# A change to a kernel

A Trainium2 kernel in raw Bass for eight cores. Each change is traced through the code before it is run; then its result is given, and at the end why.

## The inputs

From the reference program:

~~~python
D_MODEL = 1024
BATCH = 2
SEQ = 8192
DEPTH = 2
DEC_BATCH = 16
DEC_SEQ = 2048
PAST_LEN = 128
POOL_WIDTH = D_MODEL
N_POOL_GROUPS = 4
POOL_GROUP = POOL_WIDTH // N_POOL_GROUPS
POOL_WINDOWS = (2, 4, 8, 16)
CONV_WIDTH = D_MODEL
CONV_K = 3
IN_COLS = POOL_WIDTH + 3 * CONV_WIDTH + 2 * D_MODEL
FFN_HIDDEN = ((8 * D_MODEL // 3 + 255) // 256) * 256
EPS = 1e-6
kernel_name = "hybrid_pool_shortconv_encoder"
def setup_inputs(seed: int = 0) -> dict:
    key = jax.random.key(seed)
    ks = jax.random.split(key, 16)
    f32 = jnp.float32
    x_prompt = jax.random.normal(ks[0], (BATCH, SEQ, D_MODEL), f32)
    x_sample = jax.random.normal(ks[1], (DEC_BATCH, DEC_SEQ, D_MODEL), f32)
    w_in = jax.random.normal(ks[2], (DEPTH, D_MODEL, IN_COLS), f32) * D_MODEL ** -0.5
    pool_w = jax.random.normal(ks[3], (DEPTH, N_POOL_GROUPS, POOL_GROUP, POOL_GROUP), f32) * POOL_GROUP ** -0.5
    pool_scale = 1.0 + 0.1 * jax.random.normal(ks[4], (DEPTH, POOL_WIDTH), f32)
    conv_w = jax.random.normal(ks[5], (DEPTH, CONV_K, CONV_WIDTH), f32) * CONV_K ** -0.5
    w_out = jax.random.normal(ks[6], (DEPTH, D_MODEL, D_MODEL), f32) * D_MODEL ** -0.5
    w_ffn_gate = jax.random.normal(ks[7], (DEPTH, D_MODEL, FFN_HIDDEN), f32) * D_MODEL ** -0.5
    w_ffn_up = jax.random.normal(ks[8], (DEPTH, D_MODEL, FFN_HIDDEN), f32) * D_MODEL ** -0.5
    w_ffn_down = jax.random.normal(ks[9], (DEPTH, FFN_HIDDEN, D_MODEL), f32) * FFN_HIDDEN ** -0.5
    g_pre_mix = 1.0 + 0.05 * jax.random.normal(ks[10], (DEPTH, D_MODEL), f32)
    g_post_mix = 1.0 + 0.05 * jax.random.normal(ks[11], (DEPTH, D_MODEL), f32)
    g_pre_ffn = 1.0 + 0.05 * jax.random.normal(ks[12], (DEPTH, D_MODEL), f32)
    g_post_ffn = 1.0 + 0.05 * jax.random.normal(ks[13], (DEPTH, D_MODEL), f32)
    return {"x_prompt": x_prompt, "x_sample": x_sample, "w_in": w_in, "pool_w": pool_w,
            "pool_scale": pool_scale, "conv_w": conv_w, "w_out": w_out, "w_ffn_gate": w_ffn_gate,
            "w_ffn_up": w_ffn_up, "w_ffn_down": w_ffn_down, "g_pre_mix": g_pre_mix,
            "g_post_mix": g_post_mix, "g_pre_ffn": g_pre_ffn, "g_post_ffn": g_post_ffn}
~~~

## The kernel

This version passes the check below. Parts that the changes do not touch are left out, as marked.

~~~python
import collections
import contextlib
import numpy as np
import concourse.bass as bass
import concourse.mybir as mybir
from concourse.bass_utils import run_bass_kernel_spmd
F32 = mybir.dt.float32
F16 = mybir.dt.float16
BF16 = mybir.dt.bfloat16
AF = mybir.ActivationFunctionType
ALU = mybir.AluOpType
AX = mybir.AxisListType
NCORES = 8
D = 1024
KC = 8
JC = 22
DEPTH = 2
SEQ_S = 2048
HB = 26
WMAX = 768
WB = HB + WMAX + 8
NS = 8
NBMAX = 6
WIN = (2, 4, 8, 16)
EPS = 1e-6
ROWS_IN = (2 * SEQ_S + SEQ_S + 64, 2 * SEQ_S + SEQ_S + 32)
ROWS_OUT = (ROWS_IN[1], 3 * SEQ_S)
NCONST = 64 + 64 + 64 + 2
COL_SCALE, COL_TAP = 0, 8
COL_EDGE_S, COL_EDGE_P, COL_MASK = 64, 128, 192
SEC_POOL, SEC_B, SEC_C, SEC_V, SEC_GA, SEC_GB = 0, 1, 2, 3, 4, 5
IN_UNITS = ((SEC_V, SEC_C), (SEC_GB, SEC_B), (SEC_POOL, SEC_GA))
U, CV, TA, GB = 0, 1, 2, 3
# ... lines 34 to 54 left out
TILES = all_tiles()
N = len(TILES)
def blocks(width):
    return [(a, min(128, width - a)) for a in range(0, width, 128)]
FOLD_TILES = (2, 3, 4, 5)
def unit_size(kind, i):
    return 1024 if kind[0] == "d" and i == 5 else 2048
def unit_place(kind, i):
    return {"in": 0, "gu": 24, "out": 0, "d0": 4, "d1": 10}[kind] + i
def keep_tile(l, kind, i):
    return l * N // 2 + (1, 2, 2, 3, 3, 4)[(unit_place(kind, i) + (0 if kind in ("in", "gu") else 46)) % 6]
def all_units():
    out = []
    for n in range(-1, N):
        if n + 1 < N:
            out += [("in", n + 1, i) for i in range(24)]
        if n >= 0:
            out += [("gu", n, j) for j in range(JC)]
        if n + 1 < N:
            out += [("out", n + 1, i) for i in range(4)]
        if n >= 0:
            out += [("d0", n, i) for i in range(6)] + [("d1", n, i) for i in range(6)]
    return out
class Count:
    def __init__(self, seen):
        self.n = 0
        self.at_event = {}
        self.seen = seen
        self.sem = None
    def tick(self, event, by=1):
        self.n += by
        self.at_event[event] = self.n
        return by
    def also(self, event):
        self.at_event[event] = self.n
    def at(self, event):
        return self.seen.get(event, 1)
def build_once(seen):
    nc = bass.Bass("TRN2", target_bir_lowering=False)
    xin = nc.dram_tensor("xin", [ROWS_IN[0], D], F32, kind="ExternalInput").ap()
    cst = nc.dram_tensor("cst", [DEPTH, 128, NCONST], F32, kind="ExternalInput").ap()
    gains = nc.dram_tensor("gains", [DEPTH, 4, 128, D], F32, kind="ExternalInput").ap()
    w_in = nc.dram_tensor("w_in", [DEPTH, 24, 2, 128, 1024], F32, kind="ExternalInput").ap()
    w_pt = nc.dram_tensor("w_pt", [DEPTH, 4, 128, 2048], F32, kind="ExternalInput").ap()
    w_pw = nc.dram_tensor("w_pw", [DEPTH, 4, 128, 512], F32, kind="ExternalInput").ap()
    w_out = nc.dram_tensor("w_out", [DEPTH, 4, 128, 2048], F32, kind="ExternalInput").ap()
    w_gu = nc.dram_tensor("w_gu", [DEPTH, JC, 128, 2048], F32, kind="ExternalInput").ap()
    w_d = nc.dram_tensor("w_d", [DEPTH, 2, 6, 128, 2048], F32, kind="ExternalInput").ap()
    yout = nc.dram_tensor("yout", [ROWS_OUT[1], D], F32, kind="ExternalOutput").ap()
    x1 = nc.dram_tensor("x1", [ROWS_OUT[0], D], F32).ap()
    xmid = nc.dram_tensor("xmid", [DEPTH, ROWS_OUT[0], D], F32).ap()
    w_f16 = nc.dram_tensor("w_f16", [DEPTH, 46, 128, 2048], F16).ap()
    w_bf16 = nc.dram_tensor("w_bf16", [DEPTH, 16, 128, 2048], BF16).ap()
# ... lines 108 to 110 left out
    om_order, ht_order, xr_order = [], [], []
    def count(n, kind):
        return len(blocks(TILES[n].w if kind == "h" else TILES[n].fw))
    for n in (0, 1):
        ht_order += [("h", n, b) for b in range(count(n, "h"))]
    for n in range(-1, N + 1):
        if 1 <= n:
            om_order += [("d", n - 1, b) for b in range(count(n - 1, "d"))]
            xr_order += [("d", n - 1, b) for b in range(count(n - 1, "d"))]
        if 0 <= n < N - 2:
            ht_order += [("h", n + 2, b) for b in range(count(n + 2, "h"))]
        if n + 1 < N:
            om_order += [("out", n + 1, b) for b in range(count(n + 1, "out"))]
            xr_order += [("out", n + 1, b) for b in range(count(n + 1, "out"))]
            ht_order += [("f", n + 1, b) for b in range(count(n + 1, "f"))]
    om_no = {x: i for i, x in enumerate(om_order)}
    ht_no = {x: i for i, x in enumerate(ht_order)}
    xr_no = {x: i for i, x in enumerate(xr_order)}
    names = ["pe_done", "act_done", "dve_done", "pool_done", "consts"]
    names += [f"slot_loaded{i}" for i in range(NS)] + [f"{k}{i}" for k in ("fold_loaded", "fold_stored") for i in range(2)]
    names += [f"slot_stored{i}" for i in range(NS)]
    names += [f"{k}{b}" for k in ("xs_loaded", "h_turned", "f_turned") for b in range(NBMAX)]
    names += [f"gains_loaded{i}" for i in range(4)]
    names += [f"{k}{b}" for k in ("xr_loaded", "om_stored") for b in range(3)]
    sig = {n: Count(seen.get(n, {})) for n in names}
    group_order = seen.get("group_order", [])
    new_group_order = []
    pair_no = seen.get("pair_no", {})
    new_pair_no = {}
    with contextlib.ExitStack() as es:
        def sb(name, shape, dt):
            return es.enter_context(nc.sbuf_tensor(name, shape, dt))
        h_t = sb("h_t", [128, KC, WMAX], F16)
        f_t = sb("f_t", [128, KC, WMAX], F16)
        m_t = sb("m_t", [128, KC, WMAX], BF16)
        hid = sb("hid", [128, JC, WMAX], BF16)
# ... lines 147 to 161 left out
        mhalf = sb("mhalf", [128, 1], F32)
        first_sum = sb("first_sum", [128, 2], F32)
        pairs = [es.enter_context(nc.psum_tensor(f"pair{i}", [128, 1024], F32)) for i in range(4)]
        for n in names:
            sig[n].sem = es.enter_context(nc.semaphore(n))
        pe_done, act_done, dve_done, pool_done, consts = (sig[n] for n in names[:5])
        gains_loaded = [sig[f"gains_loaded{i}"] for i in range(4)]
        slot_stored = [sig[f"slot_stored{i}"] for i in range(NS)]
        slot_loaded = [sig[f"slot_loaded{i}"] for i in range(NS)]
        fold_loaded, fold_stored = ([sig[f"{k}{i}"] for i in range(2)] for k in ("fold_loaded", "fold_stored"))
        xs_loaded, h_turned, f_turned = ([sig[f"{k}{b}"] for b in range(NBMAX)]
                                         for k in ("xs_loaded", "h_turned", "f_turned"))
        xr_loaded, om_stored = ([sig[f"{k}{b}"] for b in range(3)] for k in ("xr_loaded", "om_stored"))
        def kept(l, kind, i, nel=None):
            nel = nel or unit_size(kind, i)
            return (w_f16 if kind in ("in", "gu") else w_bf16)[l, unit_place(kind, i)][:, 0:nel]
        o1 = hid[:, 0:8, :].rearrange("p a b -> p (a b)").bitcast(F32).rearrange("p (a b) -> p a b", a=NBMAX)
        def in_slot(s, kind, nel):
            return (slot16(s) if kind in ("in", "gu") else slots[s])[:, 0:nel]
        def slot16(i):
            return slots[i][:, :].bitcast(F16)
        def halves(ap, w):
            return ap[:, :].rearrange("p (a b) -> p a b", a=2)[:, :, 0:w // 2]
        def flat(ap, w):
            return ap.rearrange("p (a b) -> p a b", a=2)
        def pair_of(event):
            return pairs[pair_no.get(event, 0)]
        def col0(t):
            return HB + t.in_off
        def from16(n, kind, i):
            return n > keep_tile(TILES[n].layer, kind, i)
        def keeps(n, kind, i):
            return n == keep_tile(TILES[n].layer, kind, i)
        def x_buf(n, b):
            return xs[b % 2] if n > 0 else (xs + xr + om)[b]
        def scratch(q):
            j = 8 * (q % 2) if q < 4 else 14
            both = hid[:, j:j + 8, :].rearrange("p a b -> p (a b)").bitcast(F16)
            return both[:, 0:2048], both[:, 2048:2560], both[:, 2560:4608]
        def tensor_program(e):
            def open_pair(event):
                k = len(new_group_order)
                new_group_order.append(event)
                new_pair_no[event] = k % 4
                if k >= 4 and group_order:
                    before = group_order[k - 4]
                    if before[0] in ("V", "gb", "u", "ga", "g", "fold"):
                        e.wait_ge(act_done.sem, act_done.at(("read", before)))
                    if before[0] in ("C", "B", "out", "up", "d0", "d1"):
                        e.wait_ge(dve_done.sem, dve_done.at(("read", before)))
                return pairs[k % 4]
            def unit(kind, n, i):
                u = unit_no[(kind, n, i)]
                e.wait_ge(slot_loaded[u % NS].sem, slot_loaded[u % NS].at(u))
                return u % NS
            def used(kind, n, i):
                pe_done.also(("used", unit_no[(kind, n, i)]))
            def project(event, w, rhs, width):
                p = open_pair(event)
                hw = width // 2
                for k in range(KC):
                    for a in range(2):
                        i = e.matmul(p[:, a * 512:a * 512 + hw], lhsT=w[:, k * 128:k * 128 + 128],
                                     rhs=rhs[:, k, a * hw:a * hw + hw], start=(k == 0), stop=(k == KC - 1))
                i.then_inc(pe_done.sem, pe_done.tick(event))
            def fold(q):
                e.wait_ge(fold_loaded[q % 2].sem, fold_loaded[q % 2].at(q))
                for hf in range(2):
                    p = open_pair(("fold", q, hf))
                    for i4 in range(4):
                        for uc in range(2):
                            k = hf * 4 + i4
                            i = e.matmul(p[:, i4 * 256:i4 * 256 + 256],
                                         lhsT=scratch(q)[0][:, uc * 1024 + k * 128:uc * 1024 + k * 128 + 128],
                                         rhs=scratch(q)[1][:, uc * 256:uc * 256 + 256],
                                         start=(uc == 0), stop=(uc == 1))
                    i.then_inc(pe_done.sem, pe_done.tick(("fold", q, hf)))
            def down(kind, n):
                bl = blocks(TILES[n].fw)
                ps = []
                for us in ((0,), (1,), (2,), (3, 4, 5)):
                    for u in us:
                        unit(kind, n, u)
                    for b, (a, nr) in enumerate(bl):
# ... lines 246 to 252 left out
                        if us[-1] == 5:
                            i.then_inc(pe_done.sem, pe_done.tick((kind, n, "block", b)))
                    if us[-1] < 5:
                        i.then_inc(pe_done.sem, pe_done.tick((kind, n, "part", us[0])))
                    for u in us:
                        used(kind, n, u)
            fold(0)
            fold(1)
            def mixer(n):
                t = TILES[n]
                for b in range(len(blocks(t.w))):
                    e.wait_ge(h_turned[b].sem, h_turned[b].at(n))
                for c in range(KC):
                    for i, names2 in enumerate((("V", "C"), ("gb", "B"), ("u", "ga"))):
                        s = unit("in", n, 3 * c + i)
                        for a in range(2):
                            project((names2[a], n, c), slot16(s)[:, a * 1024:a * 1024 + 1024], h_t, t.w)
                        used("in", n, 3 * c + i)
                    if n == 0 and c < 2:
                        fold(c + 2)
                    if n in FOLD_TILES and c == 3:
                        fold(4 + n - FOLD_TILES[0])
            def gate_up(n):
                t = TILES[n]
                for b in range(len(blocks(t.fw))):
                    e.wait_ge(f_turned[b].sem, f_turned[b].at(n))
                for j in range(JC):
                    s = unit("gu", n, j)
                    project(("g", n, j), slot16(s)[:, 0:1024], f_t, t.fw)
                    project(("up", n, j), slot16(s)[:, 1024:2048], f_t, t.fw)
                    used("gu", n, j)
            def mixer_out(n):
                e.wait_ge(pool_done.sem, pool_done.at(("m", n, KC - 1)))
                for b, (a, nr) in enumerate(blocks(TILES[n].fw)):
                    p = open_pair(("out", n, b))
                    for k in range(KC):
# ... lines 289 to 291 left out
                        for hf in range(2):
                            i = e.matmul(p[0:nr, hf * 512:hf * 512 + 512], lhsT=m_t[:, k, a:a + nr],
                                         rhs=slots[s][:, (k % 2) * 1024 + hf * 512:(k % 2) * 1024 + hf * 512 + 512],
                                         start=(k == 0), stop=(k == KC - 1))
                    i.then_inc(pe_done.sem, pe_done.tick(("out", n, b)))
                for i in range(4):
                    used("out", n, i)
            for n in range(-1, N):
# ... lines 300 to 305 left out
                if n >= 0:
                    e.wait_ge(dve_done.sem, dve_done.at(("hid", n, JC - 1)))
                    down("d0", n)
                    down("d1", n)
        def scalar_program(e):
            e.preload_act_table_set("silu_and_others")
            squares = []
            def square_sum(src, nr, kind, b, event):
                k = len(squares)
                squares.append(event)
                if k >= 1:
                    e.wait_ge(act_done.sem, act_done.at(squares[k - 1]))
                e.activation(out=junk[0:nr, 0:src.shape[-1]], in_=src, func=AF.Square,
                             accum_out=ssq[0:nr, kind, b:b + 1]).then_inc(act_done.sem, act_done.tick(event))
            def norm1_squares(n, b):
                nr = blocks(TILES[n].w)[b][1]
                e.wait_ge(xs_loaded[b].sem, xs_loaded[b].at(n))
                if n > 0:
                    e.wait_ge(pool_done.sem, pool_done.at(("r", 0, n - 1, b)))
                square_sum(x_buf(n, b)[0:nr, :], nr, 0, b, ("ss", 0, n, b))
            def mid_squares(n, b):
                nr = blocks(TILES[n].fw)[b][1]
                e.wait_ge(dve_done.sem, dve_done.at(("xm", n, b)))
                square_sum(om[om_no[("out", n, b)] % 3][0:nr, :], nr, 2, b, ("ss", 2, n, b))
            for l in range(DEPTH):
                e.wait_ge(consts.sem, 32)
            def fold_copy(q):
                for hf in range(2):
                    e.wait_ge(pe_done.sem, pe_done.at(("fold", q, hf)))
                    if q >= 2:
                        e.wait_ge(fold_stored[q % 2].sem, fold_stored[q % 2].at(q - 2))
                    e.activation(out=scratch(q)[2][:, hf * 1024:hf * 1024 + 1024], in_=pair_of(("fold", q, hf))[:, :],
                                 func=AF.Copy).then_inc(act_done.sem, act_done.tick(("read", ("fold", q, hf))))
            def keep_weights(kind, n, i):
                if keeps(n, kind, i):
                    u = unit_no[(kind, n, i)]
                    s = u % NS
                    e.wait_ge(slot_loaded[s].sem, slot_loaded[s].at(u))
                    e.dma_start(out=kept(TILES[n].layer, kind, i), in_=in_slot(s, kind, unit_size(kind, i))).then_inc(
                        slot_stored[s].sem, slot_stored[s].tick(u, 16))
            for b in range(len(blocks(TILES[0].w))):
                norm1_squares(0, b)
            fold_copy(0)
            fold_copy(1)
            def mixer(n):
                t = TILES[n]
                for c in range(KC):
                    buf = mix[c % 2]
                    e.wait_ge(pool_done.sem, pool_done.at(("histin", n, c)))
                    for what, kind in (("V", CV), ("gb", GB), ("u", U), ("ga", TA)):
                        dst = flat(buf[:, kind, HB:HB + t.w], t.w)
                        src = halves(pair_of((what, n, c)), t.w)
                        e.wait_ge(pe_done.sem, pe_done.at((what, n, c)))
                        if what == "V":
                            i = e.activation(out=dst, in_=src, func=AF.Copy)
                        elif what == "u":
                            i = e.activation(out=dst, in_=src, func=AF.Copy, scale=cs[t.layer][:, COL_SCALE + c:COL_SCALE + c + 1])
                        else:
                            i = e.activation(out=dst, in_=src, func=AF.Tanh, scale=0.5)
                        i.then_inc(act_done.sem, act_done.tick(("read", (what, n, c))))
                    for i in range(3):
                        keep_weights("in", n, 3 * c + i)
                    if n == 0 and c < 2:
                        fold_copy(c + 2)
                    if n in FOLD_TILES and c == 3:
                        fold_copy(4 + n - FOLD_TILES[0])
                    if n == 0 and c >= 5:
                        norm1_squares(1, c - 5)
            def gate_up(n):
                t = TILES[n]
                for j in range(JC):
                    e.wait_ge(pe_done.sem, pe_done.at(("g", n, j)))
                    if j >= 4:
                        e.wait_ge(dve_done.sem, dve_done.at(("hid", n, j - 4)))
                    elif n + 1 < N and j % 2 == 0:
                        e.wait_ge(pool_done.sem, pool_done.at(("m", n + 1, 6 + j // 2)))
                    e.activation(out=flat(tmp[j % 4][:, 0:t.fw], t.fw), in_=halves(pair_of(("g", n, j)), t.fw),
                                 func=AF.Silu).then_inc(act_done.sem, act_done.tick(("read", ("g", n, j))))
                    keep_weights("gu", n, j)
                    if n + 2 < N and j % 3 == 1 and j // 3 < count(n + 2, "h"):
                        norm1_squares(n + 2, j // 3)
            def mixer_out(n):
                for i in range(4):
                    keep_weights("out", n, i)
                bl = blocks(TILES[n].fw)
                for b, (a, nr) in enumerate(bl):
                    e.wait_ge(pe_done.sem, pe_done.at(("out", n, b)))
                    square_sum(pair_of(("out", n, b))[0:nr, :], nr, 1, b, ("ss", 1, n, b))
                    if b >= 2:
                        mid_squares(n, b - 2)
                for b in range(len(bl) - 2, len(bl)):
                    mid_squares(n, b)
            def down(half, n):
                for i in range(6):
                    keep_weights(f"d{half}", n, i)
                for b, (a, nr) in enumerate(blocks(TILES[n].fw)):
                    e.wait_ge(dve_done.sem, dve_done.at((f"o{half}", n, b)))
                    square_sum((o0, o1)[half][0:nr, b, :], nr, 3 + half, b, ("ss", 3 + half, n, b))
# ... lines 404 to 416 left out
        def vector_program(e):
            def step(ins, event):
                ins.then_inc(dve_done.sem, dve_done.tick(event))
            def own(event):
                e.wait_ge(dve_done.sem, dve_done.at(event))
            def stt(out, in0, scalar, in1, op0, op1):
                return e.scalar_tensor_tensor(out=out, in0=in0, scalar=scalar, in1=in1, op0=op0, op1=op1)
            def tt(out, in0, in1, op):
                return e.tensor_tensor(out=out, in0=in0, in1=in1, op=op)
            def scaled_by_r(kind, src, nr, b, gain, event):
                k = ht_no[event]
                if k >= 3:
                    was = ht_order[k - 3]
                    turned = (h_turned if was[0] == "h" else f_turned)[was[2]]
                    e.wait_ge(turned.sem, turned.at(was[1]))
                e.wait_ge(pool_done.sem, pool_done.at(("r", kind, event[1], b)))
                step(stt(ht[k % 3][0:nr, :], src, rst[0:nr, kind, b:b + 1], gain[0:nr, :], ALU.mult, ALU.mult), event)
            def norm1(n, b):
                t = TILES[n]
                nr = blocks(t.w)[b][1]
                if b == 0:
                    e.wait_ge(gains_loaded[0].sem, gains_loaded[0].at(t.layer))
                e.wait_ge(xs_loaded[b].sem, xs_loaded[b].at(n))
                scaled_by_r(0, x_buf(n, b)[0:nr, :], nr, b, g_pre[0], ("h", n, b))
            def norm2(n, b):
                t = TILES[n]
                nr = blocks(t.fw)[b][1]
                if b == 0:
                    e.wait_ge(gains_loaded[2].sem, gains_loaded[2].at(t.layer))
                scaled_by_r(2, om[om_no[("out", n, b)] % 3][0:nr, :], nr, b, g_pre[1], ("f", n, b))
            def om_free(key):
                k = om_no[key]
                if k >= 3:
                    was = om_order[k - 3]
                    e.wait_ge(om_stored[(k - 3) % 3].sem, om_stored[(k - 3) % 3].at(was))
                    if was[0] == "out":
                        e.wait_ge(act_done.sem, act_done.at(("ss", 2, was[1], was[2])))
                        own(("f",) + was[1:])
                return om[k % 3]
            e.memset(mhalf[:], -0.5).then_inc(dve_done.sem, dve_done.tick("mhalf"))
            e.wait_ge(consts.sem, 32)
            for b in range(len(blocks(TILES[0].w))):
                norm1(0, b)
            def mixer(n):
# ... lines 461 to 463 left out
                for c in range(KC):
# ... lines 465 to 467 left out
                    ws, cv = tmp[2 * (c % 2)][:, 0:fw], tmp[2 * (c % 2) + 1][:, 0:fw]
                    e.wait_ge(pe_done.sem, pe_done.at(("C", n, c)))
                    e.wait_ge(act_done.sem, act_done.at(("read", ("V", n, c))))
                    dst = flat(buf[:, CV, HB:HB + t.w], t.w)
                    step(tt(dst, halves(pair_of(("C", n, c)), t.w), dst, ALU.mult), ("read", ("C", n, c)))
                    e.wait_ge(pe_done.sem, pe_done.at(("B", n, c)))
                    e.wait_ge(act_done.sem, act_done.at(("read", ("gb", n, c))))
                    dst = flat(buf[:, GB, HB:HB + t.w], t.w)
# ... lines 476 to 503 left out
                        own(("edge", n, c))
                    if t.edge_r is not None:
                        step(tt(ws[:, t.edge_r:t.edge_r + 8], ws[:, t.edge_r:t.edge_r + 8], cst_l[:, base + 8:base + 16], ALU.mult),
                             ("edge", n, c))
                        own(("edge", n, c))
                    step(stt(ws, ws, 1.0 / wdw, buf[:, U, f0:f0 + fw], ALU.mult, ALU.subtract), ("ya", n, c))
                    own(("ya", n, c))
                    e.wait_ge(act_done.sem, act_done.at(("read", ("ga", n, c))))
                    step(stt(ws, buf[:, TA, f0:f0 + fw], 1.0, ws, ALU.add, ALU.mult), ("gated", n, c))
                    if n >= 2 and c < count(n - 2, "d"):
                        down_norm(n - 2, c)
                    if n == 0 and c >= 5:
                        norm1(1, c - 5)
            def gate_up(n):
                t = TILES[n]
                if n == 0:
                    for b in range(2):
                        e.wait_ge(fold_stored[b].sem, fold_stored[b].at(2 + b))
                if n + 1 in FOLD_TILES:
                    q = 4 + n + 1 - FOLD_TILES[0]
                    e.wait_ge(fold_stored[q % 2].sem, fold_stored[q % 2].at(q))
                for j in range(JC):
                    e.wait_ge(pe_done.sem, pe_done.at(("up", n, j)))
                    e.wait_ge(act_done.sem, act_done.at(("read", ("g", n, j))))
                    step(tt(flat(hid[:, j, 0:t.fw], t.fw), halves(pair_of(("up", n, j)), t.fw), flat(tmp[j % 4][:, 0:t.fw], t.fw),
                            ALU.mult), ("read", ("up", n, j)))
                    dve_done.also(("hid", n, j))
                    if n + 2 < N and j % 3 == 2 and j // 3 < count(n + 2, "h"):
                        norm1(n + 2, j // 3)
            def mixer_out(n):
# ... lines 534 to 550 left out
            def down_copy(half, n, b):
                nr = blocks(TILES[n].fw)[b][1]
                kind = f"d{half}"
                e.wait_ge(pe_done.sem, pe_done.at((kind, n, "block", b)))
                step(e.tensor_copy(out=(o0, o1)[half][0:nr, b, :],
                                   in_=pair_of((kind, n, b // 2))[0:nr, (b % 2) * 512:(b % 2) * 512 + 512]), (f"o{half}", n, b))
                dve_done.also(("read", (kind, n, b // 2)))
            def down_norm(n, b):
                key = ("d", n, b)
                nr = blocks(TILES[n].fw)[b][1]
                o = om_free(key)
                if b == 0:
                    e.wait_ge(gains_loaded[3].sem, gains_loaded[3].at(TILES[n].layer))
                e.wait_ge(pool_done.sem, pool_done.at(("r", 3, n, b)))
                for half, src in enumerate((o0, o1)):
                    step(stt(o[0:nr, half * 512:half * 512 + 512], src[0:nr, b, :], rst[0:nr, 3, b:b + 1],
                             g_post[1][0:nr, half * 512:half * 512 + 512], ALU.mult, ALU.mult), ("od", n, b))
                own(("od", n, b))
                e.wait_ge(xr_loaded[xr_no[key] % 3].sem, xr_loaded[xr_no[key] % 3].at(key))
                step(tt(o[0:nr, :], o[0:nr, :], xr[xr_no[key] % 3][0:nr, :], ALU.add), ("xo", n, b))
            for n in range(-1, N):
                if n + 1 < N:
                    mixer(n + 1)
                if n == -1:
                    for b in range(3, count(1, "h")):
                        norm1(1, b)
                if n == N - 1:
                    for b in range(count(n - 1, "d")):
                        down_norm(n - 1, b)
                if n >= 0:
                    gate_up(n)
                if n + 1 < N:
                    mixer_out(n + 1)
                if n >= 0:
                    nb = count(n, "d")
                    for b in range(nb):
                        down_copy(0, n, b)
                    for b in range(nb):
                        down_copy(1, n, b)
                        if n == N - 1 and b >= 1:
                            down_norm(n, b - 1)
            down_norm(N - 1, count(N - 1, "d") - 1)
        def gpsimd_program(e):
            def step(ins, event):
                ins.then_inc(pool_done.sem, pool_done.tick(event))
            def own(event):
                e.wait_ge(pool_done.sem, pool_done.at(event))
            def load(u):
                if u >= len(units):
                    return
                kind, n, i = units[u]
                l = TILES[n].layer
                s = u % NS
                if u >= NS:
                    e.wait_ge(pe_done.sem, pe_done.at(("used", u - NS)))
                    if keeps(units[u - NS][1], units[u - NS][0], units[u - NS][2]):
                        e.wait_ge(slot_stored[s].sem, slot_stored[s].at(u - NS))
                nel = unit_size(kind, i)
                if from16(n, kind, i):
                    e.dma_start(out=in_slot(s, kind, nel), in_=kept(l, kind, i)).then_inc(
                        slot_loaded[s].sem, slot_loaded[s].tick(u, 16))
                elif kind == "in" and i % 3 == 2:
                    q = l * 4 + i // 6
                    if n == l * N // 2:
                        e.wait_ge(fold_stored[q % 2].sem, fold_stored[q % 2].at(q))
                    e.dma_start(out=slot16(s)[:, 0:1024], in_=kept(l, kind, i, 1024)).then_inc(
                        slot_loaded[s].sem, slot_loaded[s].tick(("first", u), 16))
                    e.dma_start(out=slot16(s)[:, 1024:2048], in_=w_in[l, i, 1]).then_inc(
                        slot_loaded[s].sem, slot_loaded[s].tick(u, 16))
                elif kind == "in":
                    e.dma_start(out=slot16(s).rearrange("p (a b) -> p a b", a=2), in_=w_in[l, i].rearrange("a p b -> p a b")).then_inc(
                        slot_loaded[s].sem, slot_loaded[s].tick(u, 16))
                elif kind == "gu":
                    e.dma_start(out=slot16(s), in_=w_gu[l, i]).then_inc(slot_loaded[s].sem, slot_loaded[s].tick(u, 16))
                elif kind == "out":
                    e.dma_start(out=slots[s][:, :], in_=w_out[l, i]).then_inc(slot_loaded[s].sem, slot_loaded[s].tick(u, 16))
                else:
                    e.dma_start(out=slots[s][:, 0:nel], in_=w_d[l, int(kind[1]), i][:, 0:nel]).then_inc(
                        slot_loaded[s].sem, slot_loaded[s].tick(u, 16))
            def after(kind, n, i):
                load(unit_no[(kind, n, i)] + NS)
            def rstd(kind, n, b, nr, eps, event=None):
                a = ssq[0:nr, kind, b:b + 1]
                if kind == 3:
                    e.wait_ge(act_done.sem, act_done.at(("ss", 4, n, b)))
                    step(e.tensor_tensor(out=a, in0=a, in1=ssq[0:nr, 4, b:b + 1], op=ALU.add), ("both", n, b))
                    own(("both", n, b))
                else:
                    e.wait_ge(act_done.sem, act_done.at(("ss", kind, n, b)))
                step(e.tensor_scalar(out=a, in0=a, scalar1=1.0 / D, scalar2=eps, op0=ALU.mult, op1=ALU.add), ("mean", kind, n, b))
                own(("mean", kind, n, b))
                step(e.tensor_tensor(out=rst[0:nr, kind, b:b + 1], in0=a, in1=mhalf[0:nr, :], op=ALU.pow), event or ("r", kind, n, b))
# ... lines 643 to 656 left out
            def hist_in(n, c):
                t = TILES[n]
                buf = mix[c % 2]
                if t.first:
                    step(e.memset(buf[:, :, 0:HB], 0.0), ("histin", n, c))
                else:
                    step(e.tensor_copy(out=buf[:, :, 0:HB], in_=hist[:, c, :, :]), ("histin", n, c))
                if t.last:
                    step(e.memset(buf[:, 0:2, HB + t.w:HB + t.w + 8], 0.0), ("histin", n, c))
            def load_gain(l, i):
                dst = (g_pre[0], g_post[0], g_pre[1], g_post[1])[i]
                e.dma_start(out=dst[:, :], in_=gains[l, i]).then_inc(gains_loaded[i].sem, gains_loaded[i].tick(l, 16))
            for l in range(DEPTH):
                e.dma_start(out=cs[l][:, :], in_=cst[l]).then_inc(consts.sem, consts.tick(l, 16))
            def load_fold(q):
                if 2 <= q < 4:
                    e.wait_ge(pe_done.sem, pe_done.at(("fold", q - 2, 1)))
                if q >= 4:
                    t = FOLD_TILES[0] + q - 4
                    e.wait_ge(pe_done.sem, pe_done.at(("d1", t - 2, "block", count(t - 2, "d") - 1)))
                e.dma_start(out=scratch(q)[0], in_=w_pt[q // 4, q % 4]).then_inc(
                    fold_loaded[q % 2].sem, fold_loaded[q % 2].tick(("first", q), 16))
                e.dma_start(out=scratch(q)[1], in_=w_pw[q // 4, q % 4]).then_inc(
                    fold_loaded[q % 2].sem, fold_loaded[q % 2].tick(q, 16))
            load_gain(0, 0)
            load(0)
            load_fold(0)
            e.wait_ge(dve_done.sem, dve_done.at("mhalf"))
            for b, (a, nr) in enumerate(blocks(TILES[0].w)):
                norm1_rstd(0, b)
                if b == 1:
                    load(1)
                if b == 3:
                    load_fold(1)
            for u in range(2, NS):
                load(u)
            load_fold(2)
            load_fold(3)
            for i in range(1, 4):
                load_gain(0, i)
            hist_in(0, 0)
            hist_in(0, 1)
            def mixer(n):
                t = TILES[n]
                for c in range(KC):
                    for i in range(3):
                        after("in", n, 3 * c + i)
                    if n in FOLD_TILES and c == 0:
                        load_fold(4 + n - FOLD_TILES[0])
                    if n > 0 and c == 0:
                        e.wait_ge(pe_done.sem, pe_done.at(("out", n - 1, count(n - 1, "out") - 1)))
                    e.wait_ge(dve_done.sem, dve_done.at(("gated", n, c)))
                    step(e.tensor_tensor(out=m_t[:, c, 0:t.fw], in0=tmp[2 * (c % 2)][:, 0:t.fw], in1=tmp[2 * (c % 2) + 1][:, 0:t.fw],
# ... lines 710 to 720 left out
            def gate_up(n):
                if n == N // 2 - 2:
                    e.wait_ge(dve_done.sem, dve_done.at(("h", n + 1, count(n + 1, "h") - 1)))
                    load_gain(1, 0)
                if n == N // 2 - 1:
                    e.wait_ge(dve_done.sem, dve_done.at(("f", n, count(n, "f") - 1)))
                    load_gain(1, 1)
                    load_gain(1, 2)
                if n == N // 2:
                    e.wait_ge(dve_done.sem, dve_done.at(("od", n - 1, count(n - 1, "d") - 1)))
                    load_gain(1, 3)
                for j in range(JC):
                    after("gu", n, j)
                    if n + 2 < N and j % 3 == 1 and j // 3 < count(n + 2, "h"):
                        norm1_rstd(n + 2, j // 3)
            def mixer_out(n):
                bl = blocks(TILES[n].fw)
                for b, (a, nr) in enumerate(bl):
                    if b == len(bl) - 1:
                        for i in range(4):
                            after("out", n, i)
                    rstd(1, n, b, nr, 4 * EPS)
                    if b >= 1:
                        rstd(2, n, b - 1, bl[b - 1][1], EPS)
                rstd(2, n, len(bl) - 1, bl[-1][1], EPS)
            def down(n):
                bl = blocks(TILES[n].fw)
                for i in range(6):
                    after("d0", n, i)
                for i in range(3):
                    after("d1", n, i)
                for b, (a, nr) in enumerate(bl):
                    if b == len(bl) - 1:
                        for i in range(3, 6):
                            after("d1", n, i)
                    rstd(3, n, b, nr, EPS)
# ... lines 757 to 768 left out
        def sync_program(e):
            def load_xs(n, b):
                t = TILES[n]
                a, nr = blocks(t.w)[b]
                if t.layer == 1:
                    for k in range(3):
                        e.wait_ge(om_stored[k].sem, om_stored[k].at(("upto", n, b, k)))
                if n > 0 and b >= 2:
                    e.wait_ge(dve_done.sem, dve_done.at(("h", n, b - 2)))
                elif n > 0:
                    pb = len(blocks(TILES[n - 1].w))
                    e.wait_ge(dve_done.sem, dve_done.at(("h", n - 1, pb - 1)))
                e.dma_start(out=x_buf(n, b)[0:nr, :], in_=layer_in[t.layer][t.in_row + a:t.in_row + a + nr, :]).then_inc(
                    xs_loaded[b].sem, xs_loaded[b].tick(n, 16))
            def turn(event, turned, dst):
                kind, n, b = event
                t = TILES[n]
                a, nr = blocks(t.w if kind == "h" else t.fw)[b]
                k = ht_no[event]
                e.wait_ge(dve_done.sem, dve_done.at(event))
                e.dma_start_transpose(out=dst[:, :, a:a + nr], in_=ht[k % 3][0:nr, :]).then_inc(
                    turned[b].sem, turned[b].tick(n, 16))
            def load_xr(key):
                kind, n, b = key
                t = TILES[n]
                a, nr = blocks(t.fw)[b]
                k = xr_no[key]
                if k < 3:
                    e.wait_ge(dve_done.sem, dve_done.at(("h", 0, 2 + k)))
                else:
                    was = xr_order[k - 3]
                    e.wait_ge(dve_done.sem, dve_done.at(("xm" if was[0] == "out" else "xo",) + was[1:]))
                if kind == "out":
                    r0 = t.in_row + t.in_off + a
                    src = layer_in[t.layer][r0:r0 + nr, :]
                else:
                    o = om_no[("out", n, b)]
                    e.wait_ge(om_stored[o % 3].sem, om_stored[o % 3].at(("out", n, b)))
                    src = xmid[t.layer, t.out_row + a:t.out_row + a + nr, :]
                e.dma_start(out=xr[k % 3][0:nr, :], in_=src).then_inc(xr_loaded[k % 3].sem, xr_loaded[k % 3].tick(key, 16))
            def store_om(key):
                kind, n, b = key
                t = TILES[n]
                a, nr = blocks(t.fw)[b]
                k = om_no[key]
                e.wait_ge(dve_done.sem, dve_done.at(("xm" if kind == "out" else "xo", n, b)))
                dst = xmid[t.layer] if kind == "out" else layer_out[t.layer]
                e.dma_start(out=dst[t.out_row + a:t.out_row + a + nr, :], in_=om[k % 3][0:nr, :]).then_inc(
                    om_stored[k % 3].sem, om_stored[k % 3].tick(key, 16))
            def store_fold(q):
                e.wait_ge(act_done.sem, act_done.at(("read", ("fold", q, 1))))
                for c2 in range(2):
                    e.dma_start(out=kept(q // 4, "in", 3 * (2 * (q % 4) + c2) + 2, 1024).rearrange("p (k h) -> p k h", k=KC),
                                in_=scratch(q)[2].rearrange("p (k h) -> p k h", k=KC)[:, :, c2 * 128:c2 * 128 + 128]).then_inc(
                        fold_stored[q % 2].sem, fold_stored[q % 2].tick(q, 16))
            nb0 = len(blocks(TILES[0].w))
            for b in range(nb0):
                load_xs(0, b)
            for b in range(nb0):
                turn(("h", 0, b), h_turned, h_t)
            store_fold(0)
            store_fold(1)
            def turn_h(n):
                nb = count(n, "h")
                e.wait_ge(pe_done.sem, pe_done.at(("ga", n - 1, KC - 1)))
                for b in range(nb):
                    turn(("h", n, b), h_turned, h_t)
                    if b + 2 < nb:
                        load_xs(n, b + 2)
            def down_io(n):
                nb = count(n, "d")
                for b in range(3):
                    load_xr(("d", n, b))
                for b in range(nb):
                    store_om(("d", n, b))
                    if b + 3 < nb:
                        load_xr(("d", n, b + 3))
            for n in range(-1, N):
                if n == -1:
                    load_xs(1, 0)
                    load_xs(1, 1)
                    for q in range(2, 4):
                        store_fold(q)
                    for b in range(3):
                        load_xr(("out", 0, b))
                    turn_h(1)
                if n + 2 < N and n >= 0:
                    load_xs(n + 2, 0)
                    load_xs(n + 2, 1)
                if n >= 1:
                    down_io(n - 1)
                if n + 1 in FOLD_TILES:
                    store_fold(4 + n + 1 - FOLD_TILES[0])
                if n >= 0 and n + 1 < N:
                    for b in range(3):
                        load_xr(("out", n + 1, b))
                if n >= 0 and n + 2 < N:
                    turn_h(n + 2)
                if n + 1 < N:
                    nb = count(n + 1, "out")
                    for b in range(nb):
                        store_om(("out", n + 1, b))
                        if b + 3 < nb:
                            load_xr(("out", n + 1, b + 3))
                        if b >= 2:
                            if b == 2 and n >= 0:
                                e.wait_ge(pe_done.sem, pe_done.at(("up", n, JC - 1)))
                            turn(("f", n + 1, b - 2), f_turned, f_t)
                    for b in range(nb - 2, nb):
                        turn(("f", n + 1, b), f_turned, f_t)
            down_io(N - 1)
            for k in range(3):
                e.wait_ge(om_stored[k].sem, om_stored[k].at("end"))
        block = es.enter_context(nc.Block())
        block.sync(sync_program)
        block.gpsimd(gpsimd_program)
        block.tensor(tensor_program)
        block.scalar(scalar_program)
        block.vector(vector_program)
    table = {n: c.at_event for n, c in sig.items()}
    for n in range(N // 2, N):
        for b in range(NBMAX):
# ... lines 891 to 901 left out
def build_nc():
    _, table = build_once({})
    return build_once(table)[0]
def _kmajor(a):
    kk = a.shape[0] // 128
    return np.ascontiguousarray(a.reshape(kk, 128, a.shape[1]).transpose(1, 0, 2)).reshape(128, kk * a.shape[1])
def _vec(v):
    return np.ascontiguousarray(v.reshape(KC, 128).T)
# ... lines 910 to 934 left out
def _edges(wdw, left, right):
    half = wdw // 2
    out = np.ones(16, np.float32)
    for i in range(8):
        if left:
            out[i] = wdw / (i + half - max(i - half, 0))
        if right:
            p = i - 8
            out[8 + i] = wdw / (min(p + half, 0) - (p - half))
    return out
# ... lines 945 to 986 left out
~~~

## The check

Each version is built for the chip and then run in the instruction-level simulator with its race detector on. The run must end, and the outputs must be finite and agree with the reference within bounds. A version can fail by a data race, a semaphore race, a deadlock, NaN or inf, wrong values, a read of memory that it has not written, or a refusal by the build. The simulator fills memory that was never written with NaN and refuses most reads of bytes that still belong to an earlier tile.

## Change 1, to the kernel above

~~~diff
--- before.py
+++ after.py
@@ -127,7 +127,7 @@
     ht_no = {x: i for i, x in enumerate(ht_order)}
     xr_no = {x: i for i, x in enumerate(xr_order)}
     names = ["pe_done", "act_done", "dve_done", "pool_done", "consts"]
-    names += [f"slot_loaded{i}" for i in range(NS)] + [f"{k}{i}" for k in ("fold_loaded", "fold_stored") for i in range(2)]
+    names += [f"slot_loaded{i}" for i in range(NS)] + [f"{k}{i}" for k in ("fold_loaded", "fold_stored") for i in range(4)]
     names += [f"slot_stored{i}" for i in range(NS)]
     names += [f"{k}{b}" for k in ("xs_loaded", "h_turned", "f_turned") for b in range(NBMAX)]
     names += [f"gains_loaded{i}" for i in range(4)]
@@ -168,7 +168,7 @@
         gains_loaded = [sig[f"gains_loaded{i}"] for i in range(4)]
         slot_stored = [sig[f"slot_stored{i}"] for i in range(NS)]
         slot_loaded = [sig[f"slot_loaded{i}"] for i in range(NS)]
-        fold_loaded, fold_stored = ([sig[f"{k}{i}"] for i in range(2)] for k in ("fold_loaded", "fold_stored"))
+        fold_loaded, fold_stored = ([sig[f"{k}{i}"] for i in range(4)] for k in ("fold_loaded", "fold_stored"))
         xs_loaded, h_turned, f_turned = ([sig[f"{k}{b}"] for b in range(NBMAX)]
                                          for k in ("xs_loaded", "h_turned", "f_turned"))
         xr_loaded, om_stored = ([sig[f"{k}{b}"] for b in range(3)] for k in ("xr_loaded", "om_stored"))
@@ -195,8 +195,9 @@
         def x_buf(n, b):
             return xs[b % 2] if n > 0 else (xs + xr + om)[b]
         def scratch(q):
-            j = 8 * (q % 2) if q < 4 else 14
-            both = hid[:, j:j + 8, :].rearrange("p a b -> p (a b)").bitcast(F16)
+            j = (0, 6, 12, 0, 14, 14, 14, 14)[q]
+            both = f_t[:, 0:6, :] if q == 3 else hid[:, j:j + 6, :].bitcast(F16)
+            both = both.rearrange("p a b -> p (a b)")
             return both[:, 0:2048], both[:, 2048:2560], both[:, 2560:4608]
         def tensor_program(e):
             def open_pair(event):
@@ -225,7 +226,7 @@
                                      rhs=rhs[:, k, a * hw:a * hw + hw], start=(k == 0), stop=(k == KC - 1))
                 i.then_inc(pe_done.sem, pe_done.tick(event))
             def fold(q):
-                e.wait_ge(fold_loaded[q % 2].sem, fold_loaded[q % 2].at(q))
+                e.wait_ge(fold_loaded[q % 4].sem, fold_loaded[q % 4].at(q))
                 for hf in range(2):
                     p = open_pair(("fold", q, hf))
                     for i4 in range(4):
@@ -268,8 +269,8 @@
                         for a in range(2):
                             project((names2[a], n, c), slot16(s)[:, a * 1024:a * 1024 + 1024], h_t, t.w)
                         used("in", n, 3 * c + i)
-                    if n == 0 and c < 2:
-                        fold(c + 2)
+                    if n == 0 and 1 <= c < 3:
+                        fold(c + 1)
                     if n in FOLD_TILES and c == 3:
                         fold(4 + n - FOLD_TILES[0])
             def gate_up(n):
@@ -332,8 +333,6 @@
             def fold_copy(q):
                 for hf in range(2):
                     e.wait_ge(pe_done.sem, pe_done.at(("fold", q, hf)))
-                    if q >= 2:
-                        e.wait_ge(fold_stored[q % 2].sem, fold_stored[q % 2].at(q - 2))
                     e.activation(out=scratch(q)[2][:, hf * 1024:hf * 1024 + 1024], in_=pair_of(("fold", q, hf))[:, :],
                                  func=AF.Copy).then_inc(act_done.sem, act_done.tick(("read", ("fold", q, hf))))
             def keep_weights(kind, n, i):
@@ -365,8 +364,8 @@
                         i.then_inc(act_done.sem, act_done.tick(("read", (what, n, c))))
                     for i in range(3):
                         keep_weights("in", n, 3 * c + i)
-                    if n == 0 and c < 2:
-                        fold_copy(c + 2)
+                    if n == 0 and 1 <= c < 3:
+                        fold_copy(c + 1)
                     if n in FOLD_TILES and c == 3:
                         fold_copy(4 + n - FOLD_TILES[0])
                     if n == 0 and c >= 5:
@@ -510,18 +509,18 @@
                     own(("ya", n, c))
                     e.wait_ge(act_done.sem, act_done.at(("read", ("ga", n, c))))
                     step(stt(ws, buf[:, TA, f0:f0 + fw], 1.0, ws, ALU.add, ALU.mult), ("gated", n, c))
-                    if n >= 2 and c < count(n - 2, "d"):
+                    if 2 <= n and c < count(n - 2, "d"):
                         down_norm(n - 2, c)
                     if n == 0 and c >= 5:
                         norm1(1, c - 5)
             def gate_up(n):
                 t = TILES[n]
                 if n == 0:
-                    for b in range(2):
-                        e.wait_ge(fold_stored[b].sem, fold_stored[b].at(2 + b))
+                    for b in range(4):
+                        e.wait_ge(fold_stored[b].sem, fold_stored[b].at(b))
                 if n + 1 in FOLD_TILES:
                     q = 4 + n + 1 - FOLD_TILES[0]
-                    e.wait_ge(fold_stored[q % 2].sem, fold_stored[q % 2].at(q))
+                    e.wait_ge(fold_stored[q % 4].sem, fold_stored[q % 4].at(q))
                 for j in range(JC):
                     e.wait_ge(pe_done.sem, pe_done.at(("up", n, j)))
                     e.wait_ge(act_done.sem, act_done.at(("read", ("g", n, j))))
@@ -574,9 +573,6 @@
                 if n == -1:
                     for b in range(3, count(1, "h")):
                         norm1(1, b)
-                if n == N - 1:
-                    for b in range(count(n - 1, "d")):
-                        down_norm(n - 1, b)
                 if n >= 0:
                     gate_up(n)
                 if n + 1 < N:
@@ -587,9 +583,10 @@
                         down_copy(0, n, b)
                     for b in range(nb):
                         down_copy(1, n, b)
-                        if n == N - 1 and b >= 1:
+                        if n >= N - 2 and b >= 1:
                             down_norm(n, b - 1)
-            down_norm(N - 1, count(N - 1, "d") - 1)
+                    if n >= N - 2:
+                        down_norm(n, nb - 1)
         def gpsimd_program(e):
             def step(ins, event):
                 ins.then_inc(pool_done.sem, pool_done.tick(event))
@@ -612,7 +609,7 @@
                 elif kind == "in" and i % 3 == 2:
                     q = l * 4 + i // 6
                     if n == l * N // 2:
-                        e.wait_ge(fold_stored[q % 2].sem, fold_stored[q % 2].at(q))
+                        e.wait_ge(fold_stored[q % 4].sem, fold_stored[q % 4].at(q))
                     e.dma_start(out=slot16(s)[:, 0:1024], in_=kept(l, kind, i, 1024)).then_inc(
                         slot_loaded[s].sem, slot_loaded[s].tick(("first", u), 16))
                     e.dma_start(out=slot16(s)[:, 1024:2048], in_=w_in[l, i, 1]).then_inc(
@@ -669,15 +666,13 @@
             for l in range(DEPTH):
                 e.dma_start(out=cs[l][:, :], in_=cst[l]).then_inc(consts.sem, consts.tick(l, 16))
             def load_fold(q):
-                if 2 <= q < 4:
-                    e.wait_ge(pe_done.sem, pe_done.at(("fold", q - 2, 1)))
                 if q >= 4:
                     t = FOLD_TILES[0] + q - 4
                     e.wait_ge(pe_done.sem, pe_done.at(("d1", t - 2, "block", count(t - 2, "d") - 1)))
                 e.dma_start(out=scratch(q)[0], in_=w_pt[q // 4, q % 4]).then_inc(
-                    fold_loaded[q % 2].sem, fold_loaded[q % 2].tick(("first", q), 16))
+                    fold_loaded[q % 4].sem, fold_loaded[q % 4].tick(("first", q), 16))
                 e.dma_start(out=scratch(q)[1], in_=w_pw[q // 4, q % 4]).then_inc(
-                    fold_loaded[q % 2].sem, fold_loaded[q % 2].tick(q, 16))
+                    fold_loaded[q % 4].sem, fold_loaded[q % 4].tick(q, 16))
             load_gain(0, 0)
             load(0)
             load_fold(0)
@@ -688,10 +683,13 @@
                     load(1)
                 if b == 3:
                     load_fold(1)
-            for u in range(2, NS):
+            load(2)
+            load_fold(2)
+            for u in range(3, 6):
                 load(u)
-            load_fold(2)
             load_fold(3)
+            for u in range(6, NS):
+                load(u)
             for i in range(1, 4):
                 load_gain(0, i)
             hist_in(0, 0)
@@ -820,7 +818,7 @@
                 for c2 in range(2):
                     e.dma_start(out=kept(q // 4, "in", 3 * (2 * (q % 4) + c2) + 2, 1024).rearrange("p (k h) -> p k h", k=KC),
                                 in_=scratch(q)[2].rearrange("p (k h) -> p k h", k=KC)[:, :, c2 * 128:c2 * 128 + 128]).then_inc(
-                        fold_stored[q % 2].sem, fold_stored[q % 2].tick(q, 16))
+                        fold_stored[q % 4].sem, fold_stored[q % 4].tick(q, 16))
             nb0 = len(blocks(TILES[0].w))
             for b in range(nb0):
                 load_xs(0, b)
@@ -855,7 +853,7 @@
                 if n + 2 < N and n >= 0:
                     load_xs(n + 2, 0)
                     load_xs(n + 2, 1)
-                if n >= 1:
+                if 1 <= n < N - 1:
                     down_io(n - 1)
                 if n + 1 in FOLD_TILES:
                     store_fold(4 + n + 1 - FOLD_TILES[0])
@@ -871,12 +869,15 @@
                         if b + 3 < nb:
                             load_xr(("out", n + 1, b + 3))
                         if b >= 2:
+                            if b == 2 and n == -1:
+                                e.wait_ge(fold_stored[3].sem, fold_stored[3].at(3))
                             if b == 2 and n >= 0:
                                 e.wait_ge(pe_done.sem, pe_done.at(("up", n, JC - 1)))
                             turn(("f", n + 1, b - 2), f_turned, f_t)
                     for b in range(nb - 2, nb):
                         turn(("f", n + 1, b), f_turned, f_t)
-            down_io(N - 1)
+                if n >= N - 2:
+                    down_io(n)
             for k in range(3):
                 e.wait_ge(om_stored[k].sem, om_stored[k].at("end"))
         block = es.enter_context(nc.Block())
~~~

### Trace

1. The hunks, in diff order.
 - `names` and the two lists: `fold_loaded` and `fold_stored` go from 2 to 4 semaphores each.
 - `scratch(q)`: q=0,1,2 use hid rows 0-5, 6-11, 12-17; q=3 uses f_t rows 0-5; q>=4 starts at hid row 14.
 - `fold`, `load_fold`, `store_fold`, `load`, `gate_up`: index `q % 4`.
 - Tensor and scalar `mixer`: folds 2 and 3 move from c=0,1 to c=1,2 of tile 0.
 - `fold_copy`: the `fold_stored` wait for q>=2 is removed.
 - `if 2 <= n` is a respelling. `gate_up(0)` waits on four fold stores.
 - Vector main loop: `down_norm` of tile N-2 moves from before `gate_up(N-1)` into its own down phase, and the last call moves inside the loop.
 - `load_fold`: the pe_done wait for q=2,3 is removed.
 - Prologue: order becomes load(2), load_fold(2), loads 3-5, load_fold(3), loads 6-7.
 - Sync: `down_io(N-2)` moves to the end of iteration N-2; a wait on `fold_stored[3]` precedes the first f_t turn.

2. Shapes. Six rows of 768 2-byte elements are 4608 elements, and `both[:, 2560:4608]` ends exactly there. Row 12+6=18 and row 14+6=20 both stay under JC=22; f_t has KC=8 rows. hid is BF16 and its bitcast to F16 keeps the size; f_t is already F16. The regions for q=0..3 are disjoint, and q>=4 covers the same bytes as before. Semaphores: 5+8+8+8+18+4+6 = 57, under the 256 on the core, of which some are reserved.

3. Semaphore values. Each load or store ticks 16 twice per q, so q=0..3 read 32 on their own semaphore and q=4..7 read 64. Both DMAs of a pair are in the count, so the wait needs the full 32; no intermediate count is used. Can q=4 increment while a wait for 32 is open? `load_fold(4)` waits for the d1 blocks of tile 0 on PE. PE has passed its fold 0-3 waits by then, and d1 follows `dve_done.at(("hid", n, JC - 1))`, after `gate_up(0)` waited on all four stores. The gpsimd waits on q=0..3 occur in tile 0's loads, before `load_fold(4)` in its own program, and the sync wait on `fold_stored[3]` precedes `store_fold(7)`. That closes it.

4. Prologue by hand. load(0), load_fold(0), the rstd loop with load(1) and load_fold(1), then load(2): unit in/2 has i%3==2, q=0, so gpsimd waits for `fold_stored[0]` at 32. That needs PE fold(0), the act copy after `norm1_squares`, and `store_fold(0)` after the turns of tile 0. Every rstd those turns need was issued in the preceding loop. load_fold(2) then has no wait. Loads 3, 4, 5: u=5 has q=5//6=0, already stored. load_fold(3) has no wait. u=6,7 are not i%3==2. The hist_in calls follow, so the scalar engine's histin waits are met.

5. Is there a cycle through the later folds? gpsimd c=0 loads 8-10: unit 8 has q=1, stored from the PE prologue fold. c=1 loads 11-13, q=1 again. c=2 loads 14, q=2: it waits for `used` of unit 6 (PE c=2) and for fold 2's store. PE runs fold(2) after c=1, using units 0-5; fold(2) waits only on `fold_loaded[2]` and two pairs. Its pairs replace gb and B of c=1, read by act and DVE without needing fold 2. Act copies fold 2 after its c=1 reads; sync stores it after two `load_xs(1, ..)` that wait only on h of tile 0. Nothing there needs unit 14.

6. Fold 3: PE runs it after c=2, which uses units 6-8, loaded by gpsimd c=0. Act c=2 needs histin(0,2), whose issue is in left-out lines; the act c=2 read needed it before the change too. Unit 20 (q=3) is loaded in gpsimd c=4, and unit 17 still has q=17//6=2. So the q=3 wait comes two columns after the fold. Sync holds at `store_fold(3)` until PE c=2; its next work, `load_xr` and `turn_h(1)`, is wanted by c=5 and later. No cycle.

7. Removed waits at q=2,3. They protected scratch shared with q-2. Rows 12-17 and f_t are now private, so no earlier fold's store reads them. First other writer of hid is `gate_up(0)`, after four store waits. First other writer of f_t is the transpose of ("f",0,0); it sits behind `fold_stored[3]` at 32 in the b==2 trip. Does that trip exist? `load_xr(("out", 0, b))` for b in range(3) needs at least three blocks. The store follows act's copy, which follows PE's last read of the scratch, which follows both loads; all accesses to f_t are covered.

8. Removed wait at q>=4, where all four share hid rows 14-19. Can `fold_copy(5)` overwrite what store 4 still reads? Vector `gate_up(1)` waits `fold_stored[0]` at 64, then writes hid; PE d1 of tile 1 follows hid; `load_fold(5)` waits for d1 of tile 1; PE fold(5) waits for that load; act waits for PE. The chain orders the copy after store 4. q=6 and 7 repeat it with tiles 2 and 3.

9. The moved `down_norm(N-2)`. `om_order` and `xr_order` are unchanged: d(N-3), out(N-1), d(N-2), d(N-1). Vector now runs d(N-3) inside mixer(N-1), then out(N-1), then d(N-2) in the down phase, then d(N-1). Sync runs down_io(N-3), out(N-1), down_io(N-2), down_io(N-1). Both agree with the ring order, and `om_free` meets an own("f") from `mixer_out(N-1)`, already issued.

10. Deadlock in the new interleave? Vector: copy(1,b), then norm(b-1), waiting `("r", 3, n, b-1)`. That needs ss 3 and 4 of b-1, which need copies already issued. gpsimd's last loads wait for PE d1 units 3-5, but rstd(b-1) precedes them, and d1's pairs replace groups read by the d0 copies or earlier, not by later d1 copies. Sync finishes the f turns of N-1 before `down_io(N-2)`; those need only `mixer_out(N-1)` and up of N-2. The scalar main loop and part of gpsimd's are left out; the same pattern already ran for n=N-1.

11. Overlap of o1 with hid rows 0-7. `gate_up(N-1)` writes hid after the last norm, whose own("od") wait completes the o1 reads; act's squares finished through r3. Copy(1,b) writes rows 0-7 once block b of the last d1 part is done; the moved norm adds only reads of o1 and o0. rst kind 3 is rewritten only after copies of tile N-1, which follow. Same-engine order is backed by a wait here.

12. Weighing. No unordered access, unmet count or cycle was found. The riskiest new access is fold 3's scratch in f_t against the first f_t transpose; `e.wait_ge(fold_stored[3].sem, fold_stored[3].at(3))` closes it. What is left is hidden main-loop order. The forecast is a pass.

Verdict before the run: it passes the check (chance of passing: 88 in 100).

### Result

The version passed the check. It also gave the right result on a Trainium2 chip.

## Why change 1 passed

A near version failed with a semaphore race:

~~~text
SemaphoreRace: Pool (I-1780) increments semaphore 114:fold_loaded1 from 32 to 48 and is not ordered after PE (I-6761)'s wait for it >= 32, which can be met by Pool (I-1760) (incremented it to 16), Pool (I-1761) (incremented it to 32) and also by Pool (I-1761) (incremented it to 32) and this update: on hardware the wait may pass after either.
~~~

From that version to this one (the hunks that bear on the fault; 5 others are left out):

~~~diff
--- before.py
+++ after.py
@@ -128,5 +128,5 @@
     xr_no = {x: i for i, x in enumerate(xr_order)}
     names = ["pe_done", "act_done", "dve_done", "pool_done", "consts"]
-    names += [f"slot_loaded{i}" for i in range(NS)] + [f"{k}{i}" for k in ("fold_loaded", "fold_stored") for i in range(2)]
+    names += [f"slot_loaded{i}" for i in range(NS)] + [f"{k}{i}" for k in ("fold_loaded", "fold_stored") for i in range(4)]
     names += [f"slot_stored{i}" for i in range(NS)]
     names += [f"{k}{b}" for k in ("xs_loaded", "h_turned", "f_turned") for b in range(NBMAX)]
@@ -169,5 +169,5 @@
         slot_stored = [sig[f"slot_stored{i}"] for i in range(NS)]
         slot_loaded = [sig[f"slot_loaded{i}"] for i in range(NS)]
-        fold_loaded, fold_stored = ([sig[f"{k}{i}"] for i in range(2)] for k in ("fold_loaded", "fold_stored"))
+        fold_loaded, fold_stored = ([sig[f"{k}{i}"] for i in range(4)] for k in ("fold_loaded", "fold_stored"))
         xs_loaded, h_turned, f_turned = ([sig[f"{k}{b}"] for b in range(NBMAX)]
                                          for k in ("xs_loaded", "h_turned", "f_turned"))
@@ -227,5 +227,5 @@
                 i.then_inc(pe_done.sem, pe_done.tick(event))
             def fold(q):
-                e.wait_ge(fold_loaded[q % 2].sem, fold_loaded[q % 2].at(q))
+                e.wait_ge(fold_loaded[q % 4].sem, fold_loaded[q % 4].at(q))
                 for hf in range(2):
                     p = open_pair(("fold", q, hf))
@@ -673,7 +671,7 @@
                     e.wait_ge(pe_done.sem, pe_done.at(("d1", t - 2, "block", count(t - 2, "d") - 1)))
                 e.dma_start(out=scratch(q)[0], in_=w_pt[q // 4, q % 4]).then_inc(
-                    fold_loaded[q % 2].sem, fold_loaded[q % 2].tick(("first", q), 16))
+                    fold_loaded[q % 4].sem, fold_loaded[q % 4].tick(("first", q), 16))
                 e.dma_start(out=scratch(q)[1], in_=w_pw[q // 4, q % 4]).then_inc(
-                    fold_loaded[q % 2].sem, fold_loaded[q % 2].tick(q, 16))
+                    fold_loaded[q % 4].sem, fold_loaded[q % 4].tick(q, 16))
             load_gain(0, 0)
             load(0)
~~~

The easiest break lay in the `fold_loaded` counts. The base kernel used `q % 2`, so folds 1 and 3 shared a semaphore, and `load_fold` held fold 3's loads behind `pe_done.at(("fold", q - 2, 1))`. This change removes that wait. The private scratch regions replace its guard over the bytes; they cannot replace its ordering of counts.

The near version kept `fold_loaded[q % 2]`, and the passing version does not restore the wait. Its message names `fold_loaded1`: a Pool update from 32 to 48, by the counts the first DMA of `load_fold(3)`, is not ordered after PE's wait for 32, which is the one in `fold(1)`. In the prologue of the passing version, fold 2 would escape even on a shared semaphore, because `load(2)` waits for `fold_stored` of q=0, whose store follows `fold(0)`. `load(5)` waits for q=0 again, so nothing there orders fold 3's loads after the wait in `fold(1)` or after the increments which that wait counted.

With `fold_loaded[q % 4]`, q=3 no longer counts on the semaphore of q=1. The next user of q=1's semaphore is q=5, which waits for d1 of tile 1, behind `fold(1)` on PE. The deciding rule is in the message; the Trainium skill's DMA page says the same of two DMAs in flight sharing one semaphore. This version also gave the right result on a chip.

The trace in hindsight. The forecast was right. Step 3 decided it: q=0..3 wait for 32 on their own semaphores, and q=4..7 for 64 behind the d1 waits. Step 7 treats the wait removed from `load_fold` only as protection of scratch; its second role, ordering increments, is covered by step 3's counts.

Step 6 is false in "wanted by c=5 and later": c=5 and c=6 use `load_xs(1, 0)` and `load_xs(1, 1)`, issued before `store_fold(3)`. The first want is c=7, where `norm1_squares(1, 2)` needs the load issued inside `turn_h(1)`. Step 6 is also false in "units 6-8, loaded by gpsimd c=0": the prologue loads units 6 and 7, as step 4 says, and gpsimd c=0 loads only unit 8 of the three. The conclusion stands.

Steps 6 and 10 rested partly on left-out lines (`histin` issue, scalar main loop); the result settles both for this check.

To carry over. When a wait is removed because buffers became private, check whether it also ordered a later DMA's increment after an earlier wait on a shared semaphore, or after the increments which that wait counted; if nothing else does, the loads need separate semaphores, a wait for the full count of them all, or another ordering chain.
